# A change to a kernel

A Trainium2 kernel in raw Bass. Each change is traced through the code before it is run; then its result is given, and at the end why.

## The inputs

From the reference program:

~~~python
D_MODEL = 1024
BATCH = 1
SEQ = 256
DEPTH = 1
PLE_DIM = 256
EPS = 1e-6
LRU_WIDTH = 1024
LRU_BLOCKS = 8
LRU_BLOCK = LRU_WIDTH // LRU_BLOCKS
LRU_CONV = 4
LRU_C = 8.0
N_HEADS = 8
HEAD_DIM = 128
N_KV_HEADS = 2
GROUP = N_HEADS // N_KV_HEADS
ATTN_WIDTH = N_HEADS * HEAD_DIM
KV_WIDTH = N_KV_HEADS * HEAD_DIM
IDX_HEADS = 8
IDX_DIM = 64
TOPK_MAX = 256
Q_BLOCK = 128
N_BUCKETS = 32
MAX_DISTANCE = 128
D_FF = 3072
FFN_CONV = 3
IN_SPLITS = (LRU_WIDTH, LRU_WIDTH, ATTN_WIDTH, KV_WIDTH, KV_WIDTH,
             IDX_HEADS * IDX_DIM, IDX_DIM, IDX_HEADS, D_MODEL, D_MODEL)
IN_WIDTH = sum(IN_SPLITS)
CHUNK = 64
LEFT_CHUNKS = 8
BAND = (LEFT_CHUNKS + 1) * CHUNK
NEG = -1e30
A_HEADS = 8
A_HEAD_DIM = 64
A_WIDTH = A_HEADS * A_HEAD_DIM
REL_CLIP = 128
B_HEADS = 4
B_HEAD_DIM = 64
B_V_DIM = 2 * B_HEAD_DIM
B_QK_WIDTH = B_HEADS * 2 * B_HEAD_DIM
B_WIDTH = B_HEADS * B_V_DIM
T5_BUCKETS = 32
T5_MAX_DIST = 128
N_BRANCH = 2
D_FF_2 = 2816
_drawn_inputs = setup_inputs
def setup_inputs(seed=0):
    out = dict(first_inputs(seed))
    for name, value in second_inputs(seed + 1).items():
        if name != "x":
            out[name + "_2"] = value
    return out
def setup_inputs(seed=0):
    import zlib
    import numpy as np
    out = dict(_drawn_inputs(seed))
    spreads = {}
    factors = {'lru_conv_b': 3.221,
     'lru_ba': 64.0,
     'lru_bx': 40.198,
     'q_norm': 7.33,
     'k_norm': 8.0,
     'ffn_conv_b': 8.0,
     'ple_norm': 6.156,
     'ffn1_norm_2': 3.158,
     'b_gate_2': 8.0,
     'rel_bias_a_2': 22.392,
     'lambda_q2_2': 45.432,
     'lambda_k2_2': 200.0,
     'subln_g_2': 3.654,
     'ffn2_norm_2': 3.857,
     'lambda_k1_2': 2.898}
    for name, (base, spread) in spreads.items():
        noise = np.random.default_rng([zlib.crc32(name.encode()), seed]).standard_normal(out[name].shape)
        drawn = base * np.exp(spread * noise) if base else spread * noise
        out[name] = __import__('jax').numpy.asarray(drawn.astype(out[name].dtype))
    for name, factor in factors.items():
        out[name] = (out[name] * factor).astype(out[name].dtype)
    return out
~~~

## The kernel

This version passes the check below. Parts that the changes do not touch are left out, as marked.

~~~python
import math
from contextlib import ExitStack
import numpy as np
import concourse.bass as bass
from concourse import mybir
F32 = mybir.dt.float32
F32R = mybir.dt.float32r
ACT = mybir.ActivationFunctionType
ALU = mybir.AluOpType
AX = mybir.AxisListType.X
P = 128
T = 256
D = 1024
K = D // P
# ... lines 15 to 20 left out
RING = 3
SLOT = 2048
LOADED = 96
REL = 384
UNIT_COUNTS = [("KI", 1), ("QI", 2), ("K", 1), ("V", 1), ("Q", 4), ("LX0", 1), ("LG0", 1), ("LX1", 1), ("LG1", 1),
               ("LX2", 1), ("LG2", 1), ("LX3", 1), ("LG3", 1), ("RI0", 1), ("GA", 4), ("RI1", 1), ("GB", 4),
               ("YB", 4), ("YA", 4), ("WO", 4),
               ("UP1", H1), ("DN1", 24), ("PR", 1), ("PG", 4), ("UP2", H2), ("DN2", 24),
# ... lines 29 to 35 stand in the diff
    U[_name] = len(FIRST_GROUP)
    for _m in range(_n):
        FIRST_GROUP.append(len(LAST_READER))
        UNIT_NAME.append(_name)
        for _ in range(GROUPS.get(_name, 1)):
            if _name.startswith("DN"):
                LAST_READER.append("D" if _m % 3 == 2 else "-")
# ... lines 43 to 46 left out
READ_BY = {e: [0] for e in "AD"}
# ... lines 48 to 63 left out
for _name, _n in [("N0", POOL_LOWS), ("Y0", 2), ("Y1", 2), ("MRG1", 4), ("N1", POOL_LOWS), ("H1", H1), ("P", 1),
                  ("N2", POOL_LOWS), ("H2", H2), ("N4", POOL_LOWS), ("MRG2", 4), ("H3", H2)]:
    LO[_name] = _at
    _at += _n
HI, _at = {}, 0
# ... lines 69 to 75 stand in the diff
              [("lru_conv_w", 32), ("lru_conv_b", 8), ("lru_lambda", 8), ("q_norm", 1), ("k_norm", 1), ("ffn_norm", 8),
               ("ple_norm", 8), ("ffn1_norm_2", 8), ("mix_norm_2", 8), ("ffn2_norm_2", 8), ("final_norm_2", 8),
               ("subln_g_2", 1)],
# ... lines 79 to 89 left out
MIX2 = [{} for _ in range(20)]
for _e, _work in {6: dict(S=6), 8: dict(S=8, T=6), 9: dict(O=6), 10: dict(S=10, T=8), 11: dict(O=8), 12: dict(S=12, T=10),
                  13: dict(O=10), 14: dict(S=14, T=12), 15: dict(O=12), 16: dict(S=16, T=13), 17: dict(O=13),
                  18: dict(T=14), 19: dict(O=14)}.items():
    MIX2[_e] = _work
def tiles_turned(t):
    return (t, t + 1) if t < 12 else (t,)
# ... lines 97 to 103 stand in the diff
NORMS = ["mix_norm", "ffn_norm", "ple_norm", "ffn1_norm_2", "mix_norm_2", "ffn2_norm_2", "final_norm_2"]
def bucket_one_hots():
    f = np.float32
# ... lines 107 to 112 left out
    both = np.where(rel > 0, 16, 0) + np.where(n < 8, n, np.minimum(large, 15))
    buckets = np.arange(32)[:, None]
    return np.concatenate([buckets == causal[None], buckets == both[None]], axis=1).astype(f)
def build(nc, A, onehots, out):
    with ExitStack() as ctx:
        def sb(name, shape, dt=F32):
            return ctx.enter_context(nc.sbuf_tensor(name, shape, dt))
        def sem(name):
            return ctx.enter_context(nc.semaphore(name))
        raw = sb("raw", [P, RING, SLOT])
        wh = sb("wh", [P, RING, SLOT], F32R)
        wl = sb("wl", [P, RING, SLOT], F32R)
# ... lines 125 to 127 left out
        xh, xl = xx[:, :, 0, :], xx[:, :, 1, :]
        hh, hl = hx[:, :, 0, :], hx[:, :, 1, :]
# ... lines 130 to 132 left out
        page_q = sb("page_q", [P, K, T])
        bias8 = sb("bias8", [P, 8, T])
        bias4 = sb("bias4", [P, 4, T])
        vals = sb("vals", [P, 2048])
# ... lines 137 to 140 left out
        root = sb("root", [P, 512])
        pT = sb("pT", [P, 2, T])
        ident = sb("ident", [P, P])
        ones = sb("ones", [P, T])
        prm = sb("prm", [P, 256])
        cvec = sb("cvec", [P, 3, 8])
        gsub = sb("gsub", [P, 1])
        lam = sb("lam", [P, 8])
        wi_s = sb("wi_s", [P, 16])
        top8 = sb("top8", [P, 8])
        count = sb("count", [P, 2])
        nmax = sb("nmax", [P, 4, 4])
        esum = sb("esum", [P, 4, 4])
        eps = sb("eps", [P, 1])
        scrap = sb("scrap", [P, 1])
# ... lines 156 to 161 stand in the diff
        banks = [psum[:, i, :] for i in range(8)]
# ... lines 163 to 169 stand in the diff
        table3 = nc.dram_tensor("table3", (4, REL), F32).ap()
        xtok = page_x[:, :, :].rearrange("p k t -> p (k t)").rearrange("p (i d) -> p i d", i=2)
        conv, gate_b = page_x, page_x
        lgate, prod = page_g, page_g
        squares = page_y
        v1 = vals[:, 0:512]
        qidx = vals[:, 512:1536].rearrange("p (m t) -> p m t", m=4)
        kidx = vals[:, 1536:1792]
        widx = vals[64:72, 1792:2048]
# ... lines 179 to 182 left out
        prow = page_g[:, 0:len(PARAM_ROWS), 0:P]
# ... lines 184 to 193 left out
        def param(name, r=0):
            c = COLUMN[name] + r
            return prm[:, c:c + 1] if isinstance(c, int) else prm[:, bass.ds(c, 1)]
        x_loaded = [sem("x_loaded0"), sem("x_loaded1")]
        gain_loaded, gain_turned, gain_ready = sem("gain_loaded"), sem("gain_turned"), sem("gain_ready")
        p_loaded, prm_loaded, misc_loaded = sem("p_loaded"), sem("prm_loaded"), sem("misc_loaded")
        loaded = [sem(f"loaded{i}") for i in range(RING)]
        rounded = sem("rounded")
        rest = sem("rest")
        mm_done = sem("mm_done")
        read_a, read_d = sem("read_a"), sem("read_d")
# ... lines 205 to 209 left out
        x_turned, x_copied = sem("x_turned"), sem("x_copied")
# ... lines 211 to 216 left out
        sq_done, stat_done, root_done, diag_done, inv_done = (
            sem("sq_done"), sem("stat_done"), sem("root_done"), sem("diag_done"), sem("inv_done"))
        xn_done, xh_done = sem("xn_done"), sem("xh_done")
# ... lines 220 to 225 left out
        tap_done, gelu_done, lru_y, yh_done = sem("tap_done"), sem("gelu_done"), sem("lru_y"), sem("yh_done")
        wi_turned, wi_ready, ki_twice = sem("wi_turned"), sem("wi_ready"), sem("ki_twice")
        ob_copied = sem("ob_copied")
# ... lines 229 to 235 stand in the diff
        added = sem("added")
        last_add = sem("last_add")
        conv_high, conv_low = sem("conv_high"), sem("conv_low")
# ... lines 239 to 243 left out
        def group(u):
            return FIRST_GROUP[u]
        def bank(g):
            g_pr, g_qa = group(U["PR"]), group(U["QA"])
            if g_pr <= g < group(U["UP2"]):
                return banks[(1, 3, 5)[(g - g_pr) % 3]]
            if g_qa <= g < group(U["WO2"]):
                return banks[(1, 2, 0)[(g - g_qa) % 3]]
            return banks[g % 3]
# ... lines 253 to 256 left out
        def low_part(base, n=2):
            return psum[:, base:base + n, T:2 * T]
# ... lines 259 to 265 stand in the diff
        def _(sp):
            xin = A["x"][0].rearrange("(i p) d -> p i d", p=P)
            for h in range(2):
                for i in range(2):
                    sp.dma_start(xtok[:, i, h * 512:(h + 1) * 512], xin[:, i, h * 512:(h + 1) * 512]).then_inc(x_loaded[h], 16)
            def view(name):
                return A[name][0].rearrange("(k p) n -> p k n", p=P)
            def load(u, pieces, i3=0):
                if u >= RING:
                    sp.wait_ge(rest, u - RING + 1 + 3 * i3)
                transfers = pieces(raw[:, u % RING, :])
                for dst, src in transfers:
                    sp.dma_start(dst, src).then_inc(loaded[u % RING], LOADED // len(transfers))
# ... lines 279 to 355 left out
            def load_down(name, w, parts):
                wv = A[w][0].rearrange("(k p) n -> p k n", p=P)
                with sp.Fori(0, K) as c:
                    k0 = 0
# ... lines 360 to 387 left out
        def backwards(view):
            ap = [list(d) for d in view.ap]
            step, n = ap[-1]
            return bass.AP(view.tensor, view.offset + (P - 1) * step, ap[:-1] + [[P * step, n // P], [-step, P]])
        def by_half(view):
            ap = [list(d) for d in view.ap]
            step, n = ap[-1]
            return bass.AP(view.tensor, view.offset, ap[:-1] + [[P * step, n // P], [step, P]])
# ... lines 396 to 398 left out
        def o_view(t):
            if t < 12:
                i, heads = HEAD_GROUPS[t % 6]
                part = slice(0, P)
# ... lines 403 to 406 left out
            else:
                i, heads = DIFF_TILES[t - 12]
                part, tiles = slice(0, P), slice(4 + heads[0], 4 + heads[-1] + 1)
# ... lines 410 to 415 left out
        def _(act):
            def round_unit(u, i3=0):
                act.wait_ge(loaded[u % RING], LOADED * (u // RING + 1) + LOADED * i3)
                if u >= RING:
                    act.wait_ge(mm_done, group(u - RING + 1) + 3 * i3)
                w = width(u)
                act.activation(wh[:, u % RING, 0:w], raw[:, u % RING, 0:w], ACT.Copy).then_inc(rounded, 1)
            def group_done(g, i3=0):
                act.wait_ge(mm_done, g + 1 + 3 * i3)
            def evac(g, dst, src=None, func=ACT.Copy, **kw):
                group_done(g)
                act.activation(dst, bank(g)[:, :] if src is None else src, func, **kw).then_inc(read_a, 1)
            def square_x(event, value, k0, nk):
                act.wait_ge(event, value)
                act.activation(squares[:, k0:k0 + nk, :], x[:, k0:k0 + nk, :], ACT.Square).then_inc(sq_done, 1)
            def preload(func):
                act.activation(scrap[:, :], ones[:, 0:1], func)
            def rms_root(n):
                act.wait_ge(stat_done, n + 1)
                for i in range(2):
                    ins = act.activation(rms[:, i:i + 1], sum_banks[i][:, 0:1], ACT.Sqrt, bias=eps[:, :], scale=1.0 / D)
                ins.then_inc(root_done, 1)
            def copy_inv(n):
                act.wait_ge(inv_done, n + 1)
                act.activation(root[:, T:2 * T], stat_bank[:, 0:T], ACT.Copy).then_inc(inv_copied, 1)
            def norm_high(n):
                for k in range(K):
# ... lines 443 to 469 stand in the diff
            act.activation(table[0:4, 1, :], o_bank[0:4, 0:REL], ACT.Copy).then_inc(tab_sb, 1)
            act.wait_ge(tab_sb, 2)
            act.dma_start(table1, table[:, 0, :]).then_inc(table_out[0], 16)
            act.dma_start(table3, table[0:4, 1, :]).then_inc(table_out[2], 16)
            act.wait_ge(p_turned, 1)
# ... lines 475 to 484 stand in the diff
            act.wait_ge(lam_ready, 1)
            act.activation(lam[:, 2:4], lam[:, 0:2], ACT.Exp).then_inc(act_seq, 1)
            act.wait_ge(act_seq, 1)
            act.activation(cvec[:, 1, :], cvec[:, 0, :], ACT.Ln, bias=1.0).then_inc(act_seq, 1)
            act.wait_ge(act_seq, 3)
            act.activation(cvec[:, 2, :], cvec[:, 1, :], ACT.Copy, scale=-4.0).then_inc(act_seq, 1)
            act.activation(gsub[:, :], param("subln_g_2"), ACT.Copy, scale=-0.8).then_inc(act_seq, 1)
            def qk_raw(n, g, dst):
# ... lines 493 to 496 left out
                act.activation(by_half(logit[:, 2 + n % 2, :]), src, ACT.Square).then_inc(hsq, 1)
                evac(g, by_half(dst), src)
            def head_root(n, bank, w):
# ... lines 500 to 502 left out
                act.activation(hrms[:, 0:w], bank[:, 0:w], ACT.Sqrt, bias=eps[:, :], scale=1.0 / P).then_inc(hroot, 1)
# ... lines 504 to 511 left out
            def exps(a):
# ... lines 513 to 515 left out
                for n in range(len(heads)):
                    part = logit[:, a % 4, n * w:(n + 1) * w]
# ... lines 518 to 526 left out
            def o_high(t):
                part, tiles, tok, src = o_view(t)
# ... lines 529 to 533 left out
            def first_tap(m):
                g = group(U[f"LX{m}"])
                group_done(g)
                for s in range(2):
                    n = 2 * m + s
                    act.activation(conv[:, n, :], bank(g)[:, s * T:(s + 1) * T], ACT.Identity, bias=param("lru_conv_b", n),
                                   scale=param("lru_conv_w", 24 + n)).then_inc(tap_done, 1)
# ... lines 541 to 591 left out
            def lru_tanhs(b, blocks):
                if b == 1 and 0 in blocks:
                    act.wait_ge(lo_done, LO["Y0"] + 2)
                for n in blocks:
# ... lines 596 to 598 left out
                    act.activation(li[:, n, :], bank(g)[:, T:2 * T], ACT.Tanh, bias=param("lru_bx", 4 * b + n),
                                   scale=0.5).then_inc(read_a, 1)
# ... lines 601 to 660 left out
            def merged_high(n, page):
                high = (xh, hh[:, 8:16, :])[n]
# ... lines 663 to 665 left out
            def unscaled_high(n, k0, nk):
                for k in range(k0, k0 + nk):
                    high, _, t0 = unscaled(n)
# ... lines 669 to 748 left out
            def ffn_down(name, n):
                preload(ACT.Sqrt)
                def square(c, i2, xc, slot):
                    act.wait_ge(read_d, READ_BY["D"][group(U[name]) + 3 * c + 3] + i2)
                    if n in UNSCALED:
                        at = c + i2
                        out_tile = xh[:, at:at + 1, :] if isinstance(at, int) else xh[:, bass.ds(at, 1), :]
                        act.activation(out_tile, xc, ACT.Copy, scale=param(NORMS[n], at)).then_inc(ux_high, 1)
                    act.activation(squares[:, slot:slot + 1, :], xc, ACT.Square).then_inc(sq_done, 1)
                for r in range(1, 3):
                    round_unit(U[name] + r + 2)
                square(0, 0, x[:, 0:1, :], 0)
                with act.Fori(0, 3) as c2:
                    for s in range(2):
                        for r in range(3):
                            round_unit(U[name] + 3 * s + r + 5, c2 * 2)
                        act.wait_ge(added, ADDED[n] + s - 1 + c2 * 2)
                        square(s + 1, c2 * 2, x[:, bass.ds(c2 * 2 + s + 1, 1), :], 1 + s)
                for u in range(U[name] + 23, U[name] + 26):
                    if u < N_UNITS:
                        round_unit(u)
                square(7, 0, x[:, 7:8, :], 3)
# ... lines 771 to 801 left out
            for e in range(20):
# ... lines 803 to 822 left out
                else:
# ... lines 824 to 826 left out
                    act.activation(page[:, r + 1, :], ps[:, T:2 * T], ACT.Tanh, bias=param("b_gate_2", 2 * (e - 12) + 1),
                                   scale=0.5).then_inc(read_a, 1)
                if "T" in MIX2[e]:
                    for t in tiles_turned(MIX2[e]["T"]):
# ... lines 831 to 841 left out
                    exps(MIX2[e]["S"])
                    exps(MIX2[e]["S"] + 1)
# ... lines 844 to 864 left out
        def _(pool):
# ... lines 866 to 872 left out
            def split_norm(n, name):
                for k in range(POOL_LOWS):
                    pool.wait_ge(xh_done, HI[name] + k + 1)
                    high, low, t0 = normed(n)
# ... lines 877 to 905 left out
            def split_hidden(name, n_hidden, prods):
                base = seq[0]
                def one(r, i):
                    j = r + 3 * i if isinstance(i, int) else None
                    pool.wait_ge(prod_done, prods + r + 1 + 3 * i)
                    if j is None:
                        high, low = hh[:, bass.ds(i * 3 + r, 1), :], hl[:, bass.ds(i * 3 + r, 1), :]
                    else:
                        high, low = hh[:, j:j + 1, :], hl[:, j:j + 1, :]
# ... lines 915 to 955 left out
        def _(dve):
# ... lines 957 to 963 left out
            def rest_unit(u, i3=0):
                dve.wait_ge(rounded, u + 1 + 3 * i3)
# ... lines 966 to 973 stand in the diff
                dve.wait_ge(root_done, n + 1)
                need(mark(dve.reciprocal(rms[:, :], rms[:, :])))
                diag = root[:, 0:T].rearrange("p (i t) -> p i t", i=2)
                dve.tensor_tensor(diag, ident[:, :].unsqueeze(1).to_broadcast([P, 2, P]),
                                  rms[:, :].unsqueeze(2).to_broadcast([P, 2, P]), ALU.mult).then_inc(diag_done, 1)
            def norm_tiles(n):
                if n in UNSCALED:
                    dve.wait_ge(inv_copied, UNSCALED[n] + 1)
                    inv = root[:, T:2 * T]
                else:
                    dve.wait_ge(inv_done, n + 1)
                    inv = stat_bank[:, 0:T]
                for k in range(K):
                    dve.scalar_tensor_tensor(out=squares[:, k, :], in0=x[:, k, :], scalar=param(NORMS[n], k),
                                             in1=inv, op0=ALU.mult, op1=ALU.mult).then_inc(xn_done, 1)
                for k in range(POOL_LOWS, K):
                    dve.wait_ge(xh_done, HI[f"N{n}"] + k + 1)
                    high, low, t0 = normed(n)
                    dve.tensor_tensor(low[:, t0 + k, :], squares[:, k, :], high[:, t0 + k, :].bitcast(F32), ALU.subtract).then_inc(late_lows, 1)
            def normalize(n):
                norm_diag(n)
                norm_tiles(n)
            def unscaled_low(n, k0, nk):
                high, low, t0 = unscaled(n)
                for k in range(k0, k0 + nk):
                    dve.wait_ge(ux_high, 8 * UNSCALED[n] + k + 1)
                    dve.scalar_tensor_tensor(out=low[:, t0 + k, :], in0=x[:, k, :], scalar=param(NORMS[n], k),
                                             in1=high[:, t0 + k, :].bitcast(F32), op0=ALU.mult, op1=ALU.subtract).then_inc(ux_low, 1)
            def norm_behind(n, u):
# ... lines 1003 to 1006 left out
                rest_unit(u + 1)
                norm_diag(n)
# ... lines 1009 to 1021 stand in the diff
            need(n)
# ... lines 1023 to 1031 stand in the diff
            def add_scores(n):
                i, heads = HEAD_GROUPS[n]
                w = P * (i + 1)
# ... lines 1035 to 1099 left out
            def logits(a):
# ... lines 1101 to 1103 left out
                if a < 12:
                    bias = bias8[:, heads[0]:heads[-1] + 1:2, keys]
                else:
                    bias = bias4[:, heads[0] // 2:heads[-1] // 2 + 1, keys]
# ... lines 1108 to 1140 left out
            def o_low(t):
                part, tiles, tok, src = o_view(t)
# ... lines 1143 to 1145 left out
            def conv_rest(m):
                dve.wait_ge(conv_high, m + 1)
                part = slice(2 * m, 2 * m + 2)
# ... lines 1149 to 1231 left out
            def gated(name, m, page):
                g = group(U[name]) + m
                dve.wait_ge(mm_done, g + 1)
                part = page[:, 2 * m:2 * m + 2, :].rearrange("p a t -> p (a t)")
# ... lines 1236 to 1248 left out
            def add_out(name, n):
                for m in range(4):
                    u = U[name] + m
                    dve.wait_ge(mm_done, group(u) + 1)
                    if m < 3:
                        part = x[:, 2 * m:2 * m + 2, :]
# ... lines 1255 to 1260 left out
                    else:
                        for s, signal in ((0, last_add), (1, read_d)):
                            part = x[:, 6 + s, :]
# ... lines 1264 to 1267 left out
            def ffn_up(name, n_hidden, acts, lows, with_conv, n):
# ... lines 1269 to 1289 left out
                def product(r, i=0):
# ... lines 1291 to 1293 left out
                    dve.tensor_tensor(prod[:, j, :], page_x[:, 2 * j + 1, :], page_x[:, 2 * j, :], ALU.mult).then_inc(prod_done, 1)
# ... lines 1295 to 1310 left out
                    for r in range(3):
                        one(r, i)
                for r in range(3 * loops, n_hidden):
                    one(r)
                product(n_hidden - 1)
            def ffn_down(name, scale, n=0):
                g = group(U[name])
                downs = ("DN1", "DN2", "DN3").index(name)
                def add(c, xc, i9=0):
                    dve.wait_ge(mm_done, g + 3 * c + 3 + 9 * i9)
                    main, low = main_part(down_base(name, c), 1), low_part(down_base(name, c), 1)
                    dve.scalar_tensor_tensor(out=xc, in0=main, scalar=scale, in1=xc, op0=ALU.mult, op1=ALU.add).then_inc(main_added, 1)
                    dve.wait_ge(main_added, 7 * downs + c + 1 + 3 * i9)
                    dve.scalar_tensor_tensor(out=xc, in0=low, scalar=scale, in1=xc, op0=ALU.mult, op1=ALU.add).then_inc(read_d, 1)
                with dve.Fori(0, 2) as c3:
                    for s in range(3):
# ... lines 1327 to 1330 left out
                        if n in UNSCALED:
                            dve.wait_ge(ux_high, 8 * UNSCALED[n] + s + 1 + c3 * 3)
                            dve.scalar_tensor_tensor(out=xl[:, at, :], in0=x[:, at, :], scalar=param(NORMS[n], c3 * 3 + s),
                                                     in1=xh[:, at, :].bitcast(F32), op0=ALU.mult, op1=ALU.subtract).then_inc(ux_low, 1)
                        rest_unit(U[name] + 3 * s + 5, c3 * 3)
                for c in (6, 7):
# ... lines 1337 to 1339 left out
                    if c == 6:
                        add(6, x[:, 6:7, :])
                    else:
                        dve.wait_ge(mm_done, g + 3 * c + 3)
                        dve.scalar_tensor_tensor(out=x[:, 7:8, :], in0=main_part(down_base(name, 7), 1), scalar=scale, in1=x[:, 7:8, :],
                                                 op0=ALU.mult, op1=ALU.add).then_inc(read_d, 1)
# ... lines 1346 to 1358 stand in the diff
                for n, (a, b) in enumerate(((0, 2),) if m < 3 else ((0, 1), (1, 2))):
                    if m == 3 and n == 0:
                        dve.wait_ge(gate_half, 1)
                    else:
                        dve.wait_ge(read_a, READ_BY["A"][group(U["PG"] + m) + 1])
                    at = 2 * (m + n)
                    dve.tensor_tensor(part[:, a:b], part[:, a:b], pr[:, a:b], ALU.mult).then_inc(ple_mul, 1)
                    dve.wait_ge(ple_mul, at + 1)
                    xp = x[:, 2 * m + a:2 * m + b, :]
                    dve.tensor_tensor(xp, xp, part[:, a:b], ALU.add).then_inc(ple_mul, 1)
# ... lines 1369 to 1375 left out
            for e in range(3):
                g = group(U["QA"]) + e
                dve.wait_ge(mm_done, g + 1)
# ... lines 1379 to 1425 left out
        def _(pe):
            mm = pe.matmul
# ... lines 1428 to 1454 left out
            def unit_ready(u, i3=0):
                pe.wait_ge(rest, u + 1 + 3 * i3)
            def half_pair(u, s, passes=(0, 1, 2), before=None, high=xh, low=xl, t0=0):
                for k in range(K):
                    if before:
                        before(k)
                    for j in passes:
                        w = (wl if j == 2 else wh)[:, u % RING, k * 256 + s * P:k * 256 + s * P + P]
                        ins = mm(bank(group(u))[:, s * T:(s + 1) * T], w, (low if j == 1 else high)[:, t0 + k, :],
                                 start=(k == 0 and j == 0), stop=(k == K - 1 and j == passes[-1] and 1 in passes))
                return ins
            def low_ready(n, k):
                if k < POOL_LOWS:
                    pe.wait_ge(lo_done, LO[f"N{n}"] + k + 1)
                else:
                    pe.wait_ge(late_lows, (K - POOL_LOWS) * WRITTEN[n] + k - POOL_LOWS + 1)
# ... lines 1471 to 1490 left out
            def pair(u, i3=0, free=True, parts=(xh, xl, 0)):
                unit_ready(u, i3)
                g = group(u)
                if free:
                    bank_free(g)
                x_parts = dict(zip(("high", "low", "t0"), parts))
                half_pair(u, 0, **x_parts)
                half_pair(u, 1, **x_parts).then_inc(mm_done, 1)
            def tokens(u, parts=(xh, xl, 0)):
                high, low, t0 = parts
# ... lines 1501 to 1504 left out
                for i in range(2):
                    ps = bank(g)[:, i * 256:(i + 1) * 256]
                    tok = slice(i * P, i * P + P)
                    for k in range(K):
                        c = slice(k * 256, k * 256 + 256)
                        mm(ps, high[:, t0 + k, tok], wh[:, s, c], start=(k == 0), stop=False)
                        mm(ps, high[:, t0 + k, tok], wl[:, s, c], start=False, stop=False)
                        ins = mm(ps, low[:, t0 + k, tok], wh[:, s, c], start=False, stop=(k == K - 1))
                ins.then_inc(mm_done, 1)
            def sum_tile(square, first, last):
# ... lines 1515 to 1526 stand in the diff
                unit_ready(u)
                bank_free(group(u))
                half_pair(u, 0, before=lambda k: pe.wait_ge(ux_low, 8 * j + k + 1), **x_parts)
                sum_added_down(n, 0)
                sum_added_down(n, 1)
                half_pair(u, 1, **x_parts).then_inc(mm_done, 1)
                spread_inv(n)
                unit_ready(u + 1)
                bank_free(group(u + 1))
                half_pair(u + 1, 0, **x_parts)
                half_pair(u + 1, 1, **x_parts).then_inc(mm_done, 1)
            def up_first_two(u, n, both, t0):
                before = group(U[{1: "WO", 3: "PG", 5: "WO2"}[n]])
                signal, readers = (read_a, READ_BY["A"]) if n == 3 else (read_d, READ_BY["D"])
                unit_ready(u)
                pe.wait_ge(signal, readers[before + (2 if n == 3 else 1)])
                split_half(u, 0, RING_BASE[0], both, t0, lambda k: pe.wait_ge(ux_low, 8 * UNSCALED[n] + k + 1))
                sum_added(n)
                split_half(u, 1, RING_BASE[0], both, t0).then_inc(mm_done, 1)
# ... lines 1546 to 1564 left out
            def sum_added_down(n, part):
# ... lines 1566 to 1568 left out
                else:
                    pe.wait_ge(sq_done, SQ[n] + 8)
                    sum_tile(squares[:, 3, :], False, True).then_inc(stat_done, 1)
            def spread_inv(n):
                pe.wait_ge(diag_done, n + 1)
                mm(stat_bank[:, 0:T], ones[:, 0:P], root[:, 0:T], start=True, stop=True).then_inc(inv_done, 1)
# ... lines 1575 to 1580 left out
            def key_spread():
                pe.wait_ge(hdiag, 1)
                mm(stat_bank[:, :], ones[:, 0:P], root[:, :], start=True, stop=True).then_inc(hinv, 1)
            def qk_stat(n):
                pe.wait_ge(hsq, n + 1)
                head_stat(n, logit[:, 2 + n % 2, :], o_bank)
            def keep_clock(n, u):
# ... lines 1588 to 1595 stand in the diff
                for kk in range(2):
                    for i in range(2):
# ... lines 1598 to 1620 stand in the diff
                ins = pe.transpose(score_bank[0][:, a:b], prow[0:b - a, t, :], ident[0:b - a, 0:b - a])
            ins.then_inc(prm_turned, 1)
            pe.wait_ge(misc_loaded, 16 * 7)
            mm(turn_bank[0:8, 0:REL], rb32, hot[:, 0:REL], start=True, stop=True).then_inc(tab_mm, 1)
            mm(o_bank[0:4, 0:REL], t532, hot[:, REL:2 * REL], start=True, stop=True).then_inc(tab_mm, 1)
            pe.wait_ge(p_loaded, 16)
            pe.wait_ge(gain_ready, 1)
            for kk in range(2):
# ... lines 1629 to 1640 stand in the diff
                elif n >= 8:
                    pe.wait_ge(logit_done, n - 7)
            def scores(n, query, key):
# ... lines 1644 to 1646 left out
                for m, h in enumerate(heads):
                    ins = mm(score_bank[n % 2][:, m * w:(m + 1) * w], query(h)[:, i * P:i * P + P], key(h)[:, 0:w],
# ... lines 1649 to 1680 left out
            def values(t):
                part, _, _, _ = o_view(t)
# ... lines 1683 to 1698 left out
                for n, h in enumerate(heads):
                    for kt in range(i + 1):
                        b = n * (i + 1) + kt
                        if t < 12:
                            for odd in range(2):
                                c = kt * 512 + (h + odd) * 64
                                ins = mm(o_bank[64 * odd:64 * odd + 64, n * P:(n + 1) * P], va[:, c:c + 64],
                                         turned[:, odd, b * P:(b + 1) * P], start=(kt == 0), stop=(kt == i))
                        else:
                            v = vb[:, kt * 512 + h * P:kt * 512 + h * P + P]
# ... lines 1709 to 1719 stand in the diff
            qk_stat(0)
            dots(2)
            pair(5)
            key_spread()
            dots(4)
            pair(6)
# ... lines 1726 to 1732 left out
            pe.wait_ge(read_a, READ_BY["A"][group(U["Q"] + 3) + 1])
# ... lines 1734 to 1822 left out
            def ffn_down(name, parts, lows, n):
                u0, g0 = U[name], group(U[name])
                def one(c, i9=0):
                    ps = banks[down_base(name, c)]
                    pe.wait_ge(read_d, READ_BY["D"][g0] + c - 2 + i9)
                    k0 = 0
                    for r, nk in enumerate(parts):
                        u = u0 + 3 * c + r
                        unit_ready(u, i9)
                        if c == 0 and r < 2:
                            pe.wait_ge(lo_done, lows + k0 + nk)
                        for k in range(nk):
                            if c == 0 and r == 2:
                                pe.wait_ge(lo_done, lows + k0 + k + 1)
                            first, last = k0 + k == 0, k0 + k == sum(parts) - 1
                            if c == 7:
                                ins = three(ps[:, 0:T], u % RING, k * P, hh[:, k0 + k, :], hl[:, k0 + k, :], first, last)
                            else:
                                ins = split_product(ps, u % RING, k * P, hx[:, k0 + k, :, :], first, last)
                        ins.then_inc(mm_done, 1)
                        k0 += nk
                one(0)
                with pe.Fori(0, 2) as i:
                    for c in range(1, 4):
                        one(c, 3 * i)
                one(7)
                if name != "DN2":
                    sum_added_down(n, 0)
                if name == "DN3":
                    sum_added_down(n, 1)
# ... lines 1853 to 1856 left out
            for m in range(4):
                g = group(U["PR"]) + m
                bank_free(g)
                for s in range(2):
                    for k in range(2):
                        ins = three(bank(g)[:, s * T:(s + 1) * T], U["PR"] % RING, k * D + (2 * m + s) * P, hh[:, k, :], hl[:, k, :],
                                    k == 0, k == 1)
                ins.then_inc(mm_done, 1)
                if m == 0:
# ... lines 1866 to 1872 stand in the diff
            unit_ready(U["PG"])
            half_pair(U["PG"], 1, high=hh, low=hl, t0=16).then_inc(mm_done, 1)
            for m in range(1, 4):
                pair(U["PG"] + m, parts=normed(2))
            ffn_up("UP2", H2, 3)
            ffn_down("DN2", (8, 7, 7), LO["H2"], 4)
            for e in range(20):
# ... lines 1880 to 1890 left out
                if e == 6:
                    pe.wait_ge(read_d, READ_BY["D"][group(U["QA"]) + 3])
# ... lines 1893 to 1896 left out
                    for t in tiles_turned(MIX2[e]["T"]):
# ... lines 1898 to 1957 left out
~~~

## The check

Each version is built for the chip and then run in the instruction-level simulator with its race detector on. The run must end, and the outputs must be finite and agree with the reference within bounds. A version can fail by a data race, a semaphore race, a deadlock, NaN or inf, wrong values, a read of memory that it has not written, or a refusal by the build. The simulator fills memory that was never written with NaN and refuses most reads of bytes that still belong to an earlier tile. The race detector takes semaphore waits and drains, with what follows from them, as order. Queue order serves between TensorE's matmuls and transposes, except in the row-tile case below; on another engine it does not order a compute instruction's write after an earlier compute instruction's read, whatever the distance. It also counts as data races, when nothing orders them, two engines on one PSUM bank and 32-partition quadrant, reads included; two matmuls from different row tiles of one tiling mode into one bank and quadrant; and two Pool instructions in which different Q7 cores both read or both write the same 16 partitions, the cores being counted from each operand's start partition. A wait on an engine's compute instruction covers its earlier compute instructions. Most reads of SBUF or PSUM bytes last written under another tensor's name are refused, padding included.

## Change 1, to the kernel above

~~~diff
--- before.py
+++ after.py
@@ -29,7 +29,7 @@
                ("QA", 3), ("KA", 1), ("VA", 2), ("QB", 2), ("KB", 2), ("VB", 2), ("GA'", 4), ("GB'", 4),
                ("BA", 2), ("BB", 2), ("WO2", 4), ("UP3", H2), ("DN3", 24)]
 GROUPS = {"RI0": 4, "RI1": 4, "PR": 4, "BA": 2, "BB": 2}
-READER = {n: "A" for n in ("KI", "QI", "K", "V", "Q", "LG0", "LG1", "LG2", "LG3", "RI0", "GA", "RI1", "GB", "PR",
+READER = {n: "A" for n in ("K", "V", "Q", "LG0", "LG1", "LG2", "LG3", "RI0", "GA", "RI1", "GB", "PR",
                            "PG", "KA", "VA", "QB", "KB", "VB", "GA'", "GB'")}
 U, FIRST_GROUP, LAST_READER, UNIT_NAME = {}, [], [], []
 for _name, _n in UNIT_COUNTS:
@@ -69,7 +69,7 @@
 for _name, _n in [("N0", K), ("MRG1", 4), ("N1", K), ("N2", K), ("N4", K), ("MRG2", 4)]:
     HI[_name] = _at
     _at += _n
-SQ = [0, 4, 9, 17, 22, 30, 35, 43]
+SQ = [0, 0, 5, 13, 18, 26, 31, 39]
 ADDED = [0, 0, 5, 11, 16, 22, 27]
 ACC_END = [4, 8, 10, 12, 14, 16]
 PARAM_ROWS = [[("mix_norm", 8)],
@@ -97,7 +97,7 @@
 def outputs_split(t):
     return t + 1 if t < 6 else 7 + (t - 6) // 2 if t < 12 else 10 + t - 12
 CONSTS = 4
-UNSCALED = {1: 0, 3: 1, 4: 2, 5: 3}
+UNSCALED = {0: 0, 1: 1, 3: 2, 4: 3, 5: 4}
 WRITTEN = {0: 0, 1: 1, 2: 2, 4: 3}
 SCALED = {1: 3, 3: H2, 5: H2}
 SCALED_BEFORE = {1: 0, 3: 3, 5: 3 + H2}
@@ -156,6 +156,7 @@
         rms = sb("rms", [P, 2])
         hrms = sb("hrms", [P, 8])
         qinv = sb("qinv", [P, 16])
+        msq = sb("msq", [P, 2, 2])
         kgain = sb("kgain", [P, 1])
         table = sb("table", [8, 2, REL])
         psum = ctx.enter_context(nc.psum_tensor("psum", [P, 8, 512], F32))
@@ -163,7 +164,7 @@
         score_bank = banks[3:5]
         turn_bank, o_bank, stat_bank = banks[5], banks[6], banks[7]
         sum_banks = (stat_bank, o_bank)
-        turned_x = (banks[0], banks[3], banks[2], banks[1])
+        turned_x = (banks[3], banks[4], banks[5], banks[6])
         fin_banks = [banks[0], banks[1], banks[2], banks[5]]
         table1 = nc.dram_tensor("table1", (8, REL), F32).ap()
         table2 = nc.dram_tensor("table2", (8, REL), F32).ap()
@@ -229,7 +230,7 @@
         lru_exp, lru_sq, lru_m2, lru_mult, lru_h, lru_ix = (
             sem("lru_exp"), sem("lru_sq"), sem("lru_m2"), sem("lru_mult"), sem("lru_h"), sem("lru_ix"))
         merged_done = sem("merged_done")
-        early_half = sem("early_half")
+        early_round, early_half = sem("early_round"), sem("early_half")
         ux_high, ux_low = sem("ux_high"), sem("ux_low")
         inv_copied = sem("inv_copied")
         scaled = sem("scaled")
@@ -259,7 +260,7 @@
         def down_base(name, c):
             return RING_BASE[((H1 if name == "DN1" else H2) + c) % 3]
         def unscaled(n):
-            return (hh, hl, 16) if n == 1 else (xh, xl, 0)
+            return (hh, hl, 16) if n < 2 else (xh, xl, 0)
         def normed(n):
             return (hh, hl, 16) if n in (2, 4) else (xh, xl, 0)
         @block.sync
@@ -443,27 +444,45 @@
                     act.wait_ge(xn_done, K * WRITTEN[n] + k + 1)
                     high, _, t0 = normed(n)
                     act.activation(high[:, t0 + k, :], squares[:, k, :], ACT.Copy).then_inc(xh_done, 1)
+            def round_half(u, s, signal):
+                act.wait_ge(loaded[u], LOADED)
+                part = [t[:, u, :].rearrange("p (k n) -> p k n", n=256)[:, :, s * P:(s + 1) * P] for t in (wh, raw)]
+                act.activation(part[0], part[1], ACT.Copy).then_inc(signal, 1)
+            def square_tokens(h):
+                act.wait_ge(x_loaded[h], 32)
+                for i in range(2):
+                    ins = act.activation(page_q[:, 4 * h + 2 * i:4 * h + 2 * i + 2, :].rearrange("p a t -> p (a t)"), xtok[:, i, h * 512:(h + 1) * 512],
+                                         ACT.Square, accum_out=msq[:, h, i:i + 1])
+                ins.then_inc(sq_done, 1)
+            def gained_high(k0, nk):
+                for k in range(k0, k0 + nk):
+                    act.wait_ge(x_turned, k // 2 + 1)
+                    act.activation(hh[:, 16 + k, :], turned_x[k // 2][:, (k % 2) * T:(k % 2 + 1) * T], ACT.Copy,
+                                   scale=param("mix_norm", k)).then_inc(ux_high, 1)
             act.dma_start(prow[0:8, 0, :], A["mix_norm"].rearrange("l (r p) -> (l r) p", p=P)).then_inc(gain_loaded, 16)
             act.wait_ge(consts, CONSTS)
             preload(ACT.Sqrt)
-            for e in range(4):
-                square_x(x_copied, e + 1, 2 * e, 2)
             act.wait_ge(gain_turned, 1)
-            act.activation(prm[:, 0:8], score_bank[1][:, 0:8], ACT.Copy).then_inc(gain_ready, 1)
+            act.activation(prm[:, 0:8], stat_bank[:, T:T + 8], ACT.Copy).then_inc(gain_ready, 1)
+            square_tokens(0)
+            act.wait_ge(gain_ready, 1)
+            gained_high(0, 8)
             round_unit(0)
-            rms_root(0)
-            round_unit(1)
+            round_half(1, 0, early_round)
+            square_tokens(1)
+            round_half(1, 1, rounded)
+            act.wait_ge(stat_done, 1)
+            act.activation(rms[:, :], msq[:, 0, :], ACT.Sqrt, bias=eps[:, :], scale=1.0 / D).then_inc(root_done, 1)
+            round_unit(2)
+            copy_inv(0)
             norm_high(0)
-            round_unit(2)
+            act.wait_ge(read_d, 1)
+            act.dma_start(kidx[64:128, :], kidx[0:64, :]).then_inc(ki_twice, 16)
+            round_unit(3)
             act.wait_ge(prm_turned, 1)
             c = COLUMN["lru_ba"]
             act.activation(prm[:, 8:c], score_bank[0][:, 8:c], ACT.Copy)
             act.activation(prm[:, c:PARAM_START[4]], score_bank[0][:, c:PARAM_START[4]], ACT.Copy, scale=0.5).then_inc(prm_ready, 1)
-            group_done(0)
-            act.activation(kidx[0:64, :], bank(0)[0:64, 0:T], ACT.Copy)
-            act.activation(by_half(widx), backwards(bank(0)[64:72, 0:T]), ACT.Copy).then_inc(read_a, 1)
-            act.wait_ge(read_a, 1)
-            act.dma_start(kidx[64:128, :], kidx[0:64, :]).then_inc(ki_twice, 16)
             act.wait_ge(tab_mm, 1)
             act.activation(table[:, 0, :], turn_bank[0:8, 0:REL], ACT.Copy).then_inc(tab_sb, 1)
             act.wait_ge(tab_mm, 2)
@@ -475,10 +494,7 @@
             act.activation(pT[:, :, :], score_bank[1][:, :], ACT.Copy).then_inc(p_ready, 1)
             act.wait_ge(wi_turned, 1)
             act.activation(wi_s[:, :], stat_bank[:, 0:16], ACT.Copy, scale=8 ** -0.5).then_inc(wi_ready, 1)
-            round_unit(3)
-            evac(1, by_half(vals[:, 512:1024]), backwards(bank(1)[:, :]))
             round_unit(4)
-            evac(2, by_half(vals[:, 1024:1536]), backwards(bank(2)[:, :]))
             c = COLUMN["lru_lambda"]
             act.wait_ge(prm_ready, 1)
             act.activation(cvec[:, 0, :], prm[:, c:c + 8], ACT.Exp, scale=-1.0).then_inc(act_seq, 1)
@@ -966,8 +982,8 @@
                 w = width(u)
                 s = u % RING
                 dve.tensor_tensor(wl[:, s, 0:w], raw[:, s, 0:w], wh[:, s, 0:w].bitcast(F32), ALU.subtract).then_inc(rest, 1)
-            def rest_half(u, s, signal):
-                dve.wait_ge(rounded, u + 1)
+            def rest_half(u, s, signal, event, value):
+                dve.wait_ge(event, value)
                 part = [t[:, u % RING, :].rearrange("p (k n) -> p k n", n=256)[:, :, s * P:(s + 1) * P] for t in (wl, raw, wh)]
                 dve.tensor_tensor(part[0], part[1], part[2].bitcast(F32), ALU.subtract).then_inc(signal, 1)
             def norm_diag(n):
@@ -1009,13 +1025,31 @@
                 rest_unit(u + 2)
                 if n in WRITTEN:
                     norm_tiles(n)
-            for e in range(4):
+            def gained_low(k0, nk):
+                for k in range(k0, k0 + nk):
+                    dve.wait_ge(ux_high, k + 1)
+                    dve.scalar_tensor_tensor(out=hl[:, 16 + k, :], in0=turned_x[k // 2][:, (k % 2) * T:(k % 2 + 1) * T],
+                                             scalar=param("mix_norm", k), in1=hh[:, 16 + k, :].bitcast(F32),
+                                             op0=ALU.mult, op1=ALU.subtract).then_inc(ux_low, 1)
+            def copy_x(e):
                 dve.wait_ge(x_turned, e + 1)
                 dve.tensor_copy(x[:, 2 * e:2 * e + 2, :], turned_x[e][:, :]).then_inc(x_copied, 1)
+            gained_low(0, 8)
             rest_unit(0)
-            dve.wait_ge(gain_ready, 1)
-            normalize(0)
-            rest_unit(1)
+            rest_half(1, 0, early_half, early_round, 1)
+            dve.wait_ge(sq_done, 2)
+            dve.tensor_tensor(msq[:, 0, :], msq[:, 0, :], msq[:, 1, :], ALU.add).then_inc(stat_done, 1)
+            rest_half(1, 1, rest, rounded, 2)
+            norm_diag(0)
+            for e in range(4):
+                copy_x(e)
+            rest_unit(2)
+            dve.wait_ge(x_copied, 4)
+            norm_tiles(0)
+            dve.wait_ge(mm_done, 1)
+            dve.wait_ge(inv_copied, 1)
+            dve.tensor_tensor(kidx[0:64, :], bank(0)[0:64, 0:T], root[0:64, T:2 * T], ALU.mult)
+            dve.tensor_tensor(by_half(widx), backwards(bank(0)[64:72, 0:T]), backwards(root[64:72, T:2 * T]), ALU.mult).then_inc(read_d, 1)
             dve.wait_ge(misc_loaded, 16 * 7)
             for v in range(2):
                 n = mark(dve.tensor_tensor(lamp[:, v, :], lamv[:, 2 * v, :], lamv[:, 2 * v + 1, :], ALU.mult))
@@ -1023,9 +1057,14 @@
             dve.reduce_sum(lam[:, 0:2], lamp, AX).then_inc(lam_ready, 1)
             dve.wait_ge(clip_loaded, 16)
             dve.tensor_copy(clip_table[:, 0:127], clip_table[:, 127:128].to_broadcast([8, 127])).then_inc(clip_ready, 1)
+            rest_unit(3)
+            for m in range(2):
+                dve.wait_ge(mm_done, group(U["QI"]) + m + 1)
+                for s in range(2):
+                    ins = dve.tensor_tensor(by_half(qidx[:, 2 * m + s, :]), backwards(bank(group(U["QI"]) + m)[:, s * T:(s + 1) * T]),
+                                            backwards(root[:, T:2 * T]), ALU.mult)
+                ins.then_inc(read_d, 1)
             dve.wait_ge(prm_ready, 1)
-            rest_unit(2)
-            rest_unit(3)
             rest_unit(4)
             dve.wait_ge(wi_ready, 1)
             acc = [0]
@@ -1346,13 +1385,13 @@
                     if n in UNSCALED and c == 6:
                         unscaled_low(n, 6, 1)
                 if name == "DN1":
-                    rest_half(U[name] + 25, 0, early_half)
+                    rest_half(U[name] + 25, 0, early_half, rounded, U[name] + 26)
             ffn_up("UP1", H1, 0, "H1", True, 1)
             mask_bias(1, bias8)
             mask_bias(2, bias4)
             ffn_down("DN1", 1.0)
             normalize(2)
-            rest_half(U["PG"], 1, rest)
+            rest_half(U["PG"], 1, rest, rounded, U["PG"] + 1)
             rest_unit(U["PR"] + 2)
             for m in range(4):
                 part, pr = page_x[:, 2 * m:2 * m + 2, :], page_g[:, 2 * m:2 * m + 2, :]
@@ -1515,12 +1554,6 @@
                 for i in range(2):
                     ins = mm(sum_banks[i][:, 0:1], square[:, i * P:(i + 1) * P], ones[:, 0:1], start=first, stop=last)
                 return ins
-            def sum_squares(event, k0, nk):
-                pe.wait_ge(sq_done, event)
-                for k in range(k0, k0 + nk):
-                    ins = sum_tile(squares[:, k, :], k == 0, k == K - 1)
-                if k0 + nk == K:
-                    ins.then_inc(stat_done, 1)
             def first_two(u, n):
                 j = UNSCALED[n]
                 x_parts = dict(zip(("high", "low", "t0"), unscaled(n)))
@@ -1588,8 +1621,12 @@
                 for _ in range(n):
                     mm(turn_bank[:, 0:T], wh[:, u % RING, 0:P], wh[:, u % RING, 0:T], start=True, stop=True)
             pe.wait_ge(consts, CONSTS)
-            for _ in range(3):
-                mm(turn_bank[:, 0:T], ones[:, 0:P], ones[:, :], start=True, stop=True)
+            def keep_clock(n):
+                for _ in range(n):
+                    mm(bank(1)[:, 0:T], ones[:, 0:P], ones[:, :], start=True, stop=True)
+            keep_clock(2)
+            pe.wait_ge(gain_loaded, 16)
+            pe.transpose(stat_bank[:, T:T + 8], prow[0:8, 0, :], ident[0:8, 0:8]).then_inc(gain_turned, 1)
             for e in range(4):
                 if e % 2 == 0:
                     pe.wait_ge(x_loaded[e // 2], 32)
@@ -1598,23 +1635,28 @@
                         c = (2 * e + kk) * P
                         ins = pe.transpose(turned_x[e][:, kk * T + i * P:kk * T + (i + 1) * P], xtok[:, i, c:c + P], ident[:, :])
                 ins.then_inc(x_turned, 1)
-            pe.wait_ge(gain_loaded, 16)
-            pe.transpose(score_bank[1][:, 0:8], prow[0:8, 0, :], ident[0:8, 0:8]).then_inc(gain_turned, 1)
-            for e in range(4):
-                sum_squares(e + 1, 2 * e, 2)
+                if e % 2:
+                    keep_clock(e)
+            pe.wait_ge(rounded, 1)
+            w = [slice(k * 72, k * 72 + 72) for k in range(K)]
+            for k in range(K):
+                pe.wait_ge(ux_high, k + 1)
+                mm(bank(0)[0:72, 0:T], wh[:, 0, w[k]], hh[:, 16 + k, :], start=(k == 0), stop=False)
+            for k in range(K):
+                pe.wait_ge(ux_low, k + 1)
+                mm(bank(0)[0:72, 0:T], wh[:, 0, w[k]], hl[:, 16 + k, :], start=False, stop=False)
             unit_ready(0)
-            keep_clock(6, 0)
+            for k in range(K):
+                ins = mm(bank(0)[0:72, 0:T], wl[:, 0, w[k]], hh[:, 16 + k, :], start=False, stop=(k == K - 1))
+            ins.then_inc(mm_done, 1)
+            raw_parts = dict(zip(("high", "low", "t0"), unscaled(0)))
+            pe.wait_ge(early_half, 1)
+            half_pair(1, 0, **raw_parts)
+            unit_ready(1)
             spread_inv(0)
-            keep_clock(6, 0)
-            for k in range(K):
-                pe.wait_ge(xh_done, HI["N0"] + k + 1)
-                w = slice(k * 72, k * 72 + 72)
-                mm(bank(0)[0:72, 0:T], wh[:, 0, w], xh[:, k, :], start=(k == 0), stop=False)
-                mm(bank(0)[0:72, 0:T], wl[:, 0, w], xh[:, k, :], start=False, stop=False)
-            for k in range(K):
-                low_ready(0, k)
-                ins = mm(bank(0)[0:72, 0:T], wh[:, 0, k * 72:k * 72 + 72], xl[:, k, :], start=False, stop=(k == K - 1))
-            ins.then_inc(mm_done, 1)
+            half_pair(1, 1, **raw_parts).then_inc(mm_done, 1)
+            pair(2, parts=unscaled(0))
+            pe.wait_ge(x_copied, 4)
             pe.wait_ge(prm_loaded, 16 * sum(len(r) for r in PARAM_ROWS[1:]))
             for t in range(1, len(PARAM_ROWS)):
                 a, b = PARAM_START[t], PARAM_START[t + 1]
@@ -1629,12 +1671,10 @@
                 for i in range(2):
                     ins = pe.transpose(score_bank[1][:, kk * T + i * P:kk * T + (i + 1) * P], ptok[:, i, kk * P:(kk + 1) * P], ident[:, :])
             ins.then_inc(p_turned, 1)
-            pe.wait_ge(read_a, 1)
+            pe.wait_ge(read_d, 1)
             for i in range(2):
                 ins = pe.transpose(stat_bank[:, 8 * i:8 * i + 8], widx[:, i * P:(i + 1) * P], ident[64:72, 64:72])
             ins.then_inc(wi_turned, 1)
-            pair(1)
-            pair(2)
             def score_free(n):
                 if 2 <= n < 8:
                     pe.wait_ge(relu_done, n - 1)
@@ -1709,11 +1749,14 @@
                             ins = mm(o_bank[part, n * P:(n + 1) * P], v, turned[:, t % 2, b * P:(b + 1) * P],
                                      start=(kt == 0), stop=(kt == i))
                 ins.then_inc(o_done, 2 if t < 12 else 1)
+            for k in range(K):
+                pe.wait_ge(xh_done, HI["N0"] + k + 1)
+                low_ready(0, k)
             pair(3)
             pe.wait_ge(tab_sb, 2)
             pe.wait_ge(p_ready, 1)
             pe.wait_ge(wi_ready, 1)
-            pe.wait_ge(read_a, 3)
+            pe.wait_ge(read_d, READ_BY["D"][group(U["QI"]) + 2])
             pe.wait_ge(ki_twice, 16)
             dots(0)
             tokens(4)
@@ -1866,7 +1909,7 @@
                     sum_added_down(2, 1)
                 if m == 1:
                     spread_inv(2)
-            pe.wait_ge(early_half, 1)
+            pe.wait_ge(early_half, 2)
             bank_free(group(U["PG"]))
             half_pair(U["PG"], 0, (0, 2), lambda k: pe.wait_ge(xh_done, HI["N2"] + k + 1), hh, hl, 16)
             half_pair(U["PG"], 0, (1,), lambda k: low_ready(2, k), hh, hl, 16)
~~~

### Trace

1. Hunks, in order.
- READER drops KI and QI, so groups 0, 1 and 2 are read by DVE (read_d) instead of ACT.
- SQ becomes [0, 0, 5, 13, 18, 26, 31, 39].
- UNSCALED gains 0 and renumbers the others.
- SBUF msq [P,2,2] is new.
- turned_x becomes banks 3, 4, 5, 6.
- Semaphore early_round is new.
- unscaled(n) gives hh/hl at 16 for n < 2.
- ACT start: round_half, square_tokens (page_q, msq, sq_done), gained_high (turned_x to hh, ux_high). The gain is now read from stat_bank columns T:T+8.
- ACT loses the kidx, widx and qidx evacuations.
- DVE: rest_half takes an event; gained_low and copy_x are new; msq is added up; kidx, widx and qidx are scaled by root.
- DVE tail: both other rest_half calls get the new arguments.
- PE: sum_squares is removed, keep_clock is redefined, KI runs on unnormalised parts, QI pairs run earlier, and early_half is awaited at 2.

2. Start on PE. `pe.transpose(stat_bank[:, T:T + 8], ...)` follows gain_loaded 16 and the constants. ACT waits gain_turned 1, copies to prm[:, 0:8] and raises gain_ready. The next write to bank 7 is spread_inv(0), which waits diag_done 1. That follows root_done 1, an ACT instruction after the gain copy. Bank 7 is ordered here. keep_clock writes bank 1, before half_pair(1) on the same engine, and start=True there resets the bank.

3. Does any start wait close a cycle?
- ACT: gained_high(0..7) needs x_turned 4, which needs only loads and the constants. round_unit(0) gives rounded 1, round_half(1,0) gives early_round 1, square_tokens gives sq_done 2, and round_half(1,1) gives rounded 2.
- DVE: gained_low, rest 1, early_half 1, stat_done 1, rest 2, then norm_diag waits root_done 1.
- ACT raises root_done after stat_done 1. PE spread_inv waits rest 2 and diag_done 1, then raises inv_done. copy_inv raises inv_copied, and norm_tiles(0) follows after rest 3.
- DVE read_d 1 needs mm_done 1 and inv_copied 1; ACT's kidx DMA waits read_d 1; round_unit(3) then lets rest_unit(3) go.
No cycle appears in the printed lines.

4. Who reads the turned_x banks? ACT: `act.wait_ge(x_turned, k // 2 + 1)` and then a read of `turned_x[k // 2][:, (k % 2) * T:(k % 2 + 1) * T]`, raising ux_high. DVE: `dve.wait_ge(ux_high, k + 1)` and then a read of the same half bank. Trips:
- k = 0: ACT reads bank 3 columns 0:256, and ux_high becomes 1. DVE k = 0 may start and reads bank 3 columns 0:256.
- k = 1: ACT waits only x_turned 1, already true, and reads bank 3 columns 256:512. Nothing makes it wait for DVE k = 0, and DVE k = 0 does not wait for ux_high 2.
So ACT and DVE read bank 3, all four quadrants, with no order between them.

5. Do further trips escape? For k = 4, DVE reads bank 5 half 0 after ux_high 5, while ACT k = 5 reads bank 5 half 1 after x_turned 3. The same pair is loose. For k = 7, ACT is last in bank 6 and DVE 7 waits ux_high 8, so that one is ordered; DVE 6 against ACT 7 is not. All four banks have the pair (even k on DVE, k + 1 on ACT).

6. Could a wait elsewhere order them? gained_high contains no wait on ux_low or x_copied, and ACT's only other waits before it are gain_turned, x_loaded[0] and gain_ready. DVE's gained_low is its first work printed after the start. The halves being disjoint does not help: the Trainium skill's PSUM page says that two engines on one bank and quadrant collide, reads against reads and disjoint columns included. The check counts reads too. In the code before the change only DVE read turned_x, and ACT squared the SBUF copy x after x_copied, so this pairing is new.

7. copy_x on DVE comes after ux_high 8, so after every ACT read of these banks. PE's rewriting of banks 3, 5 and 6 follows `pe.wait_ge(x_copied, 4)`. Those are ordered.

8. SQ against sq_done. Before the change norm 0 raised sq_done four times (`for e in range(4): square_x`), and SQ[1] was 4. Now square_tokens raises it once per call, two calls, two in all; DVE itself waits `sq_done, 2`. Yet SQ[1] is 0 and each later entry is four less than before, where a drop of two matches the increments. sum_added_down waits `pe.wait_ge(sq_done, SQ[n] + 8)` and reads squares[:, 3, :]. For n = 2 that is 13, while the eighth square of DN1 is the (2 + 5 + 8) = 15th increment. The wait passes after the sixth square.

9. Does something else order that read? ACT's `square(7, 0, x[:, 7:8, :], 3)` writes squares slot 3 only after read_d for tile 7, and the printed PE wait there is only the sq_done one. Other lines of sum_added_down are left out, so the part-0 call is not closed here; the else branch as printed reads slot 3 two increments early. This is a second unordered access, of SBUF, met much later in the run.

10. Remaining places. rest_half(1, 0) waits early_round 1, and PE's half_pair(1, 0) waits early_half 1; DN1's rest_half makes early_half 2, matching PE's wait of 2. low_ready(0, k) and xh_done are awaited before pair(3). UNSCALED counts shift by 8 with eight ux_high increments from gained_high and eight ux_low from gained_low, so these agree. READ_BY drops three A events for three D events: one read_d after widx and one for each QI unit, which agree.

11. New operands. The kidx and widx products take one PSUM and one SBUF input, which VectorE allows, and both widx inputs start at partition 64. msq[:, 0] and msq[:, 1] are written by accum_out before sq_done 2. hh tiles 16 to 23 are written by ACT before PE reads them under ux_high. Whether an omitted line still calls the two-argument keep_clock or sum_squares cannot be told from the print.

12. Weighing. The unordered ACT and DVE reads of banks 3 to 6 are open on every schedule and are met near the start, before any SQ wait. The short SQ counts add a second race later. The forecast is a data race by a PSUM bank conflict in gained_high against gained_low.

Verdict before the run: it fails with a data race (chance of passing: 4 in 100).

### Result

The version failed with a data race.

~~~text
PsumBankConflict: PSUM bank conflict (core 0): DVE READ(psum) and the earlier Activation READ(psum) both use PSUM bank 3, partitions 0-31, and nothing orders them: the earlier instruction is Activation instruction #7 and engine DVE is only synchronized with Activation instructions through #6.
Prior Instruction I-520 : ACT Activation wait:S[x_turned]>=1 out=[dt.float32r@hx_set+8704:[[12288, 128], [1, 256]]] in=[dt.float32@psum_set+1792:[[4096, 128], [1, 256]], 0, dt.float32@prm_set+1:[[256, 128], [1, 1]], 0] func=ActivationFunctionType.Copy  update:S[ux_high]++1
Current Instruction I-2422 : DVE TensorScalarPtr wait:S[ux_high]>=1 out=[dt.float32r@hx_set+8448:[[12288, 128], [1, 256]]] in=[dt.float32@psum_set+1536:[[4096, 128], [1, 256]], dt.float32@prm_set:[[256, 128], [1, 1]], dt.float32@hx_set+8192:[[12288, 128], [1, 256]]] op0=AluOpType.mult reverse0=False op1=AluOpType.subtract reverse1=False apply_transpose=False is_tensor_scalar_addr=False is_scalar_tensor_tensor=True is_tensor_tensor_scan=False negate_second_output=False  update:S[ux_low]++1
~~~

## Trying a fix

Step 4: psum+1792 is ACT's k = 1, psum+1536 DVE's k = 0, both bank 3. DVE must wait for the bank's second ux_high. Step 8's SQ needs two start squares. Also, `n=0`, ffn_down's default for DN1, is now in UNSCALED and adds unwanted ux_low.

~~~diff
--- before.py
+++ after.py
@@ -70,5 +70,5 @@
     HI[_name] = _at
     _at += _n
-SQ = [0, 0, 5, 13, 18, 26, 31, 39]
+SQ = [0, 2, 7, 15, 20, 28, 33, 41]
 ADDED = [0, 0, 5, 11, 16, 22, 27]
 ACC_END = [4, 8, 10, 12, 14, 16]
@@ -1028,5 +1028,5 @@
             def gained_low(k0, nk):
                 for k in range(k0, k0 + nk):
-                    dve.wait_ge(ux_high, k + 1)
+                    dve.wait_ge(ux_high, k // 2 * 2 + 2)
                     dve.scalar_tensor_tensor(out=hl[:, 16 + k, :], in0=turned_x[k // 2][:, (k % 2) * T:(k % 2 + 1) * T],
                                              scalar=param("mix_norm", k), in1=hh[:, 16 + k, :].bitcast(F32),
@@ -1353,5 +1353,5 @@
                     one(r)
                 product(n_hidden - 1)
-            def ffn_down(name, scale, n=0):
+            def ffn_down(name, scale, n=2):
                 g = group(U[name])
                 downs = ("DN1", "DN2", "DN3").index(name)
~~~

DVE now enters each turned bank after both ACT reads of it, while ACT goes on in another bank; ACT never waits for DVE there, so no cycle arises. SQ again equals the increments before each norm. With 2 as its default, DN1 stays out of the UNSCALED branches, and ux_low keeps eight per norm. Left-out uses of n, buffer aliases or other start waits could still hide a fault. Chance of passing: 77 in 100.

The patched version passed the check.

The pass confirms the patched version as a whole, though it was not run on a chip. The wait on `ux_high` cures the fault and keeps the change. It gives up only the overlap of DVE's even tile with ACT's odd tile in one bank, which was the fault itself. The `SQ` and `n=2` hunks follow from printed lines, but no run tested either alone. The forecast leaves left-out uses of `n` open.

## Why change 1 failed

The deciding rule stands in the message, the stated check and the Trainium skill's PSUM page: two engines on one bank and quadrant collide, reads against reads and disjoint columns included. In the kernel before the change only DVE read `turned_x`; ACT squared `x` after `x_copied`.

By that page a chip raises PSUM_COLLISION and mostly returns wrong data when such reads overlap, so the harm is real there (not run).

The trace in hindsight. Step 4 decided it. Steps 5 and 6 carry it rightly to the other banks.

Step 6, "ACT's only other waits before it", omits `act.wait_ge(consts, CONSTS)`; the conclusion stands.

Step 10, "so these agree", is false. `def ffn_down(name, scale, n=0)` is called as `ffn_down("DN1", 1.0)`, and 0 is now in UNSCALED. The printed DN1 code therefore also raises `ux_low` at least 7 more times: 2·3 in the loop, where it writes `xl`, and one at c == 6, where `unscaled_low(0, 6, 1)` writes `hl` tile 16 + 6 = 22. The patched version has `n=2`, which is not in UNSCALED.

Step 8's count holds: 13 awaited, 15 needed. The patched SQ[2] = 7 gives 15. The first message shows neither later fault, and no run shows either alone. Step 9 rested partly on left-out lines.

To carry over. When a second engine starts to read or write PSUM banks tile by tile, check that every two accesses by the two engines to one bank and 32-partition quadrant are ordered one way or the other, not just the accesses to the tile being handed over. When a key is added to a table, check defaults such as `n=0` that were chosen to miss it.
